# A change to a kernel

A Trainium2 kernel in raw Bass. Each change is traced through the code before it is run; then its result is given, and at the end why.

## The inputs

From the reference program:

~~~python
D_MODEL = 1024
BATCH = 1
SEQ = 1024
DEPTH = 1
CHUNK = 64
N_MEM = 256
EPS = 1e-6
NEG = -1e30
A_HEADS = 8
A_KV_HEADS = 2
A_HEAD_DIM = 64
A_WINDOW = 128
A_WIN_CHUNKS = A_WINDOW // CHUNK
A_WIDTH = A_HEADS * A_HEAD_DIM
B_HEADS = 4
B_QK_DIM = 64
B_V_DIM = 2 * B_QK_DIM
B_WIDTH = B_HEADS * B_V_DIM
B_QBLOCK = 128
M_HEADS = 4
M_HEAD_DIM = 128
M_WIDTH = M_HEADS * M_HEAD_DIM
MIX_WIDTH = A_WIDTH + B_WIDTH + M_WIDTH
IN_SIZES = [
    A_WIDTH,
    A_KV_HEADS * A_HEAD_DIM,
    A_KV_HEADS * A_HEAD_DIM,
    A_WIDTH,
    2 * B_HEADS * B_QK_DIM,
    2 * B_HEADS * B_QK_DIM,
    B_WIDTH,
    B_WIDTH,
    M_WIDTH,
    M_WIDTH,
]
IN_COLS = int(sum(IN_SIZES))
IN_SPLITS = [int(v) for v in np.cumsum(IN_SIZES)[:-1]]
kernel_name = "hybrid_swa_sink_diffattn_memxattn_block"
_drawn_inputs = setup_inputs
def setup_inputs(seed: int = 0) -> dict:
    key = jax.random.key(seed)
    ks = jax.random.split(key, 16)
    f32 = jnp.float32
    x = jax.random.normal(ks[0], (BATCH, SEQ, D_MODEL), f32)
    mem = jax.random.normal(ks[1], (BATCH, N_MEM, D_MODEL), f32)
    w_in = jax.random.normal(ks[2], (DEPTH, D_MODEL, IN_COLS), f32) * D_MODEL ** -0.5
    g_norm = 1.0 + 0.02 * jax.random.normal(ks[3], (DEPTH, D_MODEL), f32)
    a_sinks = 0.5 * jax.random.normal(ks[4], (DEPTH, A_HEADS), f32)
    b_lambda_q1 = 0.1 * jax.random.normal(ks[5], (DEPTH, B_QK_DIM), f32)
    b_lambda_k1 = 0.1 * jax.random.normal(ks[6], (DEPTH, B_QK_DIM), f32)
    b_lambda_q2 = 0.1 * jax.random.normal(ks[7], (DEPTH, B_QK_DIM), f32)
    b_lambda_k2 = 0.1 * jax.random.normal(ks[8], (DEPTH, B_QK_DIM), f32)
    b_subln_g = 1.0 + 0.02 * jax.random.normal(ks[9], (DEPTH, B_V_DIM), f32)
    g_mem = 1.0 + 0.02 * jax.random.normal(ks[10], (DEPTH, D_MODEL), f32)
    w_mem_kv = jax.random.normal(ks[11], (DEPTH, D_MODEL, 2 * M_WIDTH), f32) * D_MODEL ** -0.5
    w_out = jax.random.normal(ks[12], (DEPTH, MIX_WIDTH, D_MODEL), f32) * MIX_WIDTH ** -0.5
    g_final = 1.0 + 0.02 * jax.random.normal(ks[13], (D_MODEL,), f32)
    return {"x": x, "mem": mem, "w_in": w_in, "g_norm": g_norm, "a_sinks": a_sinks,
            "b_lambda_q1": b_lambda_q1, "b_lambda_k1": b_lambda_k1,
            "b_lambda_q2": b_lambda_q2, "b_lambda_k2": b_lambda_k2,
            "b_subln_g": b_subln_g, "g_mem": g_mem, "w_mem_kv": w_mem_kv,
            "w_out": w_out, "g_final": g_final}
def setup_inputs(seed=0):
    import zlib
    import numpy as np
    out = dict(_drawn_inputs(seed))
    spreads = {}
    factors = {'g_norm': 5.28,
     'a_sinks': 8.0,
     'b_lambda_q1': 8.0,
     'b_lambda_q2': 3.511,
     'b_lambda_k2': 5.393,
     'b_subln_g': 8.0,
     'g_mem': 8.0,
     'g_final': 2.741}
    for name, (base, spread) in spreads.items():
        noise = np.random.default_rng([zlib.crc32(name.encode()), seed]).standard_normal(out[name].shape)
        drawn = base * np.exp(spread * noise) if base else spread * noise
        out[name] = __import__('jax').numpy.asarray(drawn.astype(out[name].dtype))
    for name, factor in factors.items():
        out[name] = (out[name] * factor).astype(out[name].dtype)
    return out
~~~

## The kernel

This version passes the check below. Parts that the changes do not touch are left out, as marked.

~~~python
import concourse.bass as bass
from concourse import mybir
from contextlib import ExitStack
from math import prod
F32 = mybir.dt.float32
F32R = mybir.dt.float32r
ALU = mybir.AluOpType
ACT = mybir.ActivationFunctionType
AX = mybir.AxisListType
P = 128
SEQ, D, MEM = 1024, 1024, 256
KT = D // P
ST = SEQ // P
HALF = 512
EPS = 1e-6
CHUNK = 64
HEADS = 4
DK = 64
AQ, AK, AV, AG, BQ, BK, BV, BG, MQ, MG = 0, 512, 640, 768, 1280, 1792, 2304, 2816, 3328, 3840
# ... lines 20 to 22 left out
QK_SCALE = DK ** -0.5
M_SCALE = float(P) ** -0.5
MASKED = -1e30 * 2.0 ** 8
TILES = [("bk", BK, True), ("bq", BQ, True), ("bv", BV, False), ("aq", AQ, True),
         ("ag", AG, True), ("mq", MQ, False), ("mg", MG, False), ("bg", BG, False)]
NT = len(TILES)
BUSY = (32, 12, 16)
# ... lines 30 to 35 stand in the diff
    (2, 1, 1): [("b_combine", 1)],
    (2, 1, 3): [("b_spread", 0, 0)],
    (3, 0, 0): [("b_scores", 2, 0)],
    (3, 0, 1): [("b_scores", 3, 0), ("b_combine", 2)],
# ... lines 40 to 95 left out
S_AT = numbered(*S_UNITS)
# ... lines 97 to 106 left out
S_RING, T_RING, PT_RING = 3, 2, 2
assert NS % S_RING == 0 and NTB % T_RING == 0 and NPT % PT_RING == 0 and PRE_T % T_RING == 0
NMIX = len(PT_MIX)
def build(nc, x, mem, w_in, g_norm, a_sinks, lq1, lk1, lq2, lk2, subln_g, g_mem, w_mem_kv, w_out,
          g_final, y):
    mixed = nc.dram_tensor("mixed", (MIX_TILES * P, SEQ), F32).ap()
    x_rows = x.rearrange("b (t p) d -> p (b t) d", p=P)
    y_rows = y.rearrange("b (t p) d -> p (b t) d", p=P)
    mem_rows = mem.rearrange("b (t p) d -> p (b t) d", p=P)
    w_in_v = w_in.rearrange("l (k p) n -> p (l k) n", p=P)
    w_mem_v = w_mem_kv.rearrange("l (k p) n -> p (l k) n", p=P)
# ... lines 118 to 130 left out
    with ctx:
        def sem(name):
            return ctx.enter_context(nc.semaphore(name))
        w_raw = sb("w_raw", [P, 2, KT * P])
        w_hi = sb("w_hi", [P, 2, KT * P], F32R)
        w_lo = sb("w_lo", [P, 2, KT * P], F32R)
        gates = {g: sb(f"gate_{g}", [P, SEQ]) for g in "abm"}
        ident = sb("ident", [P, P])
# ... lines 139 to 145 left out
        ssq = small[:, 8:10]
# ... lines 147 to 166 left out
        k_lo = sb("k_lo", [P, 2, SEQ], F32R)
        v_hi = sb("v_hi", [P, ST, P], F32R)
        v_lo = sb("v_lo", [P, ST, P], F32R)
        x_hi = sb("x_hi", [P, KT, SEQ], F32R)
        x_lo = sb("x_lo", [P, KT, SEQ], F32R)
# ... lines 172 to 174 left out
        mk_raw = sb("mk_raw", [P, HEADS, MEM])
# ... lines 176 to 182 left out
        a_k = sb("a_k", [P, CHUNK + SEQ])
        a_v = sb("a_v", [P, 2 * ST, P])
# ... lines 185 to 195 left out
        mem_hi = q_b[:, :, :].rearrange("p a n -> p (a n)").rearrange("p (k n) -> p k n", k=KT)
        mem_lo = k_b[:, :, :].rearrange("p a n -> p (a n)").rearrange("p (k n) -> p k n", k=KT)
        mem_raw = [sb_over(f"mem_raw{n}", [P, D], begins["p_hi"] + n * D * 4, begins["mk_raw"]) for n in range(2)]
        rows_raw = [logits[:, 0, 0, :], logits[:, 0, 1, :]]
        rows = [logits[:, 1, 0, :], logits[:, 1, 1, :]]
        g_norm_b, g_mem_b, mv_t = gates["a"], gates["b"], gates["m"]
        av_t = b_out
# ... lines 203 to 209 left out
        wo_raw = [sb_over(f"wo_raw{j + 1}", [P, D], b + D * 4, b + WO)
                  for j, b in enumerate(wo_begins[:MIX_TILES - 1])]
        MIX = MIX_TILES * P * 4
        spread_end = begins["mk_raw"] + 2 * HEADS * MEM * 4
        mix_raw = [sb_over("mix_raw0", [P, MIX_TILES, P], spread_end - MIX, spread_end),
                   sb_over("mix_raw1", [P, MIX_TILES, P], begins["b_bias"], main_end)]
        mix_hi = [sb_over("mix_hi0", [P, MIX_TILES, P], begins["v_hi"], begins["x_hi"], F32R),
# ... lines 217 to 221 left out
        x_res = sb_over("x_res", [P, 2, D], rows_begin, begins["b_out"])
        y_row = sb_over("y_row", [P, 2, D], rows_begin + 2 * D * 4, begins["b_out"])
        y_sq = sb_over("y_sq", [P, D], rows_begin + 4 * D * 4, begins["b_out"])
        g_fin = sb_over("g_fin", [P, D], rows_begin + 5 * D * 4, begins["b_out"])
        assert main_end <= nc.sbuf_usable_end, main_end
        acc = ctx.enter_context(nc.psum_tensor("acc", [P, 2, HALF], F32))
        score = ctx.enter_context(nc.psum_tensor("score", [P, S_RING, HALF], F32))
        trans = ctx.enter_context(nc.psum_tensor("trans", [P, T_RING, HALF], F32))
        mixo = ctx.enter_context(nc.psum_tensor("mixo", [P, HALF], F32))
        y_acc = [score[:, 0, :], score[:, 1, :], trans[:, 0, :], trans[:, 1, :]]
# ... lines 232 to 237 stand in the diff
        gmem_full = sem("gmem_full")
        gnorm_full = sem("gnorm_full")
        rows_std = sem("rows_std")
        rows_sq = sem("rows_sq")
        mean_made = sem("mean_made")
        rows_inv = sem("rows_inv")
        rows_done = sem("rows_done")
        acc_full = sem("acc_full")
        acc_part = sem("acc_part")
        acc_free = sem("acc_free")
        t_full = sem("t_full")
        t_hi = sem("t_hi")
        t_free = sem("t_free")
# ... lines 251 to 269 left out
        mkv_hi = sem("mkv_hi")
# ... lines 271 to 285 left out
        const_made = sem("const_made")
        zeros_made = sem("zeros_made")
# ... lines 288 to 309 left out
        def at(number, h, per_turn, before=0):
            return h * per_turn + (before + number + 1)
        def raw_at(w, h):
            return h * (NT // 2 * 32) + 32 * ((PRE_TILES + w) // 2 + 1)
        @block.sync
        def _(sp):
            def load_tile(view, slot, cols, split):
                dst = w_raw[:, slot, :].rearrange("p (k n) -> p k n", k=KT)
                if split is not None:
                    for c in range(2):
                        sp.dma_start(dst[:, :, c * DK:(c + 1) * DK], view[:, :, bass.ds(cols + c * split, DK)])\
                          .then_inc(raw_full[slot], 16)
                else:
# ... lines 323 to 353 stand in the diff
                step = DK if two else P
                sp.wait_ge(w_lo_done, at(w - 2, h, NT, PRE_TILES))
                load_tile(w_in_v, w % 2, h * step + (col + (step if w >= NT else 0)), 4 * DK if two else None)
            def spill(g, h):
# ... lines 358 to 361 left out
                sp.dma_start(mixed_v[:, bass.ds(h * 3 + "abm".index(g), 1), :],
                             gates[g][:, :].rearrange("p (a n) -> p a n", a=1)).then_inc(spilled[g], 16)
            with sp.Fori(0, HEADS - 1) as h:
# ... lines 365 to 370 left out
            n_tiles = PRE_TILES + NT * HEADS
            def load_wo(j):
# ... lines 373 to 376 left out
                for c, row in enumerate((first, second)):
                    sp.dma_start(dst[c * DK:(c + 1) * DK, :], w_out_v[row:row + DK, :])\
                      .then_inc(wo_full[j - 1] if j else raw_full[0], 16)
            def load_mix(par, t, part):
                js, done = ((slice(0, 9), mix_full), (slice(9, 12), mix_last))[part]
                sp.dma_start(mix_raw[par][:, js, :], mixed_v[:, js, bass.ds(t * P, P)]).then_inc(done[par], 16)
            def load_residual(par, t):
                sp.dma_start(x_res[:, par:par + 1, :], x_rows[:, bass.ds(t, 1), :]).then_inc(res_full[par], 16)
            H = HEADS - 1
            sp.wait_ge(w_lo_done, n_tiles - 1)
# ... lines 387 to 399 left out
            sp.wait_ge(acc_full, PRE_ACC + 2 * NT * HEADS)
# ... lines 401 to 412 left out
            sp.wait_ge(t_free, PRE_T + NTB * HEADS)
# ... lines 414 to 417 left out
            sp.dma_start(g_fin[:, :], g_final.partition_broadcast(P)).then_inc(gfin_full, 16)
# ... lines 419 to 435 left out
            with sp.Fori(0, ST // 2 - 2) as n:
                next_pair(n + 1, (n * 4 + 7, n * 4 + 9))
            for par in range(2):
                store(par, ST // 2 - 1)
            for par in range(2):
                sp.wait_ge(stored[par], 16 * ST)
        @block.scalar
        def _(act):
            def take_w_hi(slot):
                for s in range(2):
                    cols = slice(s * HALF, (s + 1) * HALF)
                    act.activation(w_hi[:, slot, cols], w_raw[:, slot, cols], ACT.Copy).then_inc(w_hi_done, 1)
            def split_hi(n):
# ... lines 449 to 501 stand in the diff
                       .then_inc(mkv_hi, 1)
                    act.activation(mv_hi[:, :, :].rearrange("p a n -> p (a n)"),
                                   mv_raw[:, bass.ds(h, 1), :, :].rearrange("p h a n -> p (h a n)"), ACT.Copy)\
                       .then_inc(mkv_hi, 1)
                def weights(w):
                    slot = w % 2
                    act.wait_ge(raw_full[slot], raw_at(w, h))
                    act.wait_ge(acc_full, at(2 * w - 3, h, 2 * NT, PRE_ACC))
                    take_w_hi(slot)
                def evacuate(w, s):
                    name = TILES[w][0]
                    cols = slice(s * HALF, (s + 1) * HALF)
                    if name in ("bv", "aq"):
                        return
                    act.wait_ge(acc_full, at(2 * w + s, h, 2 * NT, PRE_ACC))
                    if name == "bk":
                        for c in range(2):
                            for half in range(2):
                                act.activation(k_b[half * DK:(half + 1) * DK, c, cols],
                                               acc[c * DK:(c + 1) * DK, s, :], ACT.Copy).then_inc(acc_part, 1)
                    elif name == "bq":
                        for c in range(2):
                            act.activation(q_b[c * DK:(c + 1) * DK, c, cols], acc[c * DK:(c + 1) * DK, s, :],
                                           ACT.Copy, scale=QK_SCALE).then_inc(acc_part, 1)
                    elif name == "mq":
                        act.wait_ge(s_full, at(S_AT[("b", 7, 1, 1)], h, NS))
                        act.activation(q_m_hi[:, cols], acc[:, s, :], ACT.Copy).then_inc(acc_part, 1)
                    else:
                        g = name[0]
                        act.wait_ge(spilled[g], h * 16)
                        act.activation(gates[g][:, cols], acc[:, s, :], ACT.Tanh, scale=0.5).then_inc(acc_part, 1)
                def b_scores(i, p):
# ... lines 534 to 536 left out
                    act.wait_ge(b_neg_made, at(i, h, ST))
                    for c in range(2):
                        act.activation(logits[:, i % 2, c, 0:width], logits[:, i % 2, c, 0:width], ACT.Exp,
                                       bias=b_neg[:, 2 * (i % 2) + c:2 * (i % 2) + c + 1],
                                       accum_out=b_sum[:, 2 * (i % 2) + c:2 * (i % 2) + c + 1])\
                           .then_inc(b_exp, 1)
                def take_hi(step, out):
                    bank = T_AT[step] % T_RING
                    act.wait_ge(t_full, at(T_AT[step], h, NTB, PRE_T))
                    act.activation(out, trans[:, bank, :], ACT.Copy).then_inc(t_hi, 1)
# ... lines 547 to 550 left out
                def p_slot_free(n):
                    if n < PT_RING:
                        act.wait_ge(pt_done, h * NMIX)
                        act.wait_ge(t_full, h * NTB + PRE_T)
# ... lines 555 to 558 left out
                    else:
                        act.wait_ge(t_full, at(T_AT[last], h, NTB, PRE_T))
# ... lines 561 to 564 left out
                def m_norm(m):
                    act.wait_ge(m_neg_made, at(m, h, 4))
                    bank = S_AT[("m", m)] % S_RING
                    if m > 0:
                        act.wait_ge(t_full, at(T_AT[("m_spread", m - 1)], h, NTB, PRE_T))
                    else:
                        act.wait_ge(t_full, h * NTB + PRE_T)
# ... lines 572 to 575 left out
                def a_scores(m):
                    act.wait_ge(a_off_made, at(m, h, 4))
                    for n in range(4):
                        act.activation(a_band[:, n, :], a_band[:, n, :], ACT.Exp, bias=a_neg[:, n:n + 1],
                                       accum_out=a_sum[:, n:n + 1])
# ... lines 581 to 612 left out
            def mix_hi_part(par, js, arrived, full):
                act.wait_ge(arrived[par], full)
                act.activation(mix_hi[par][:, js, :], mix_raw[par][:, js, :], ACT.Copy).then_inc(mix_hi_done, 1)
            def wo_hi_part(j):
                act.wait_ge(wo_full[j - 1], 32)
                act.activation(wo[j - 1][:, 0, :], wo_raw[j - 1][:, :], ACT.Copy).then_inc(wo_hi_done, 1)
            act.wait_ge(pt_done, at(PT_MIX[("b_spread", 3, 3)], HEADS - 1, NMIX))
            mix_hi_part(0, slice(0, 3), mix_full, 16)
            act.wait_ge(t_full, at(T_AT[("b_spread", 3, 3)], HEADS - 1, NTB, PRE_T))
# ... lines 622 to 632 left out
            def finish_row(par, z):
                for s in range(2):
                    cols = slice(s * HALF, (s + 1) * HALF)
                    act.wait_ge(y_added[par], z * 2 + (s + 1))
                    act.activation(y_sq[:, cols], y_row[:, par, cols], ACT.Square,
                                   accum_out=y_ssq[:, 2 * par + s:2 * par + s + 1]).then_inc(y_sqd, 1)
# ... lines 639 to 647 left out
            for par in range(2):
                finish_row(par, ST // 2 - 1)
        @block.gpsimd
        def _(pool):
            pool.memset(eps, EPS).then_inc(const_made, 1)
            pool.memset(ident[:, :], 0.0).then_inc(mask_made, 1)
            pool.wait_ge(mask_made, 1)
            pool.affine_select(out=ident[:, :], in_=ident[:, :], compare_op=ALU.not_equal, fill=1.0,
                               base=0, pattern=[[-1, P]], channel_multiplier=1).then_inc(const_made, 1)
            pool.memset(a_k[:, 0:CHUNK], 0.0).then_inc(const_made, 1)
            pool.iota(b_bias[:, :], [[1, SEQ + P]], base=-(SEQ - P), channel_multiplier=-1,
                      allow_small_or_imprecise_dtypes=True).then_inc(const_made, 1)
            pool.iota(a_bias[:, :, :, :], [[0, 4], [1, P]], base=-CHUNK, channel_multiplier=-1,
                      allow_small_or_imprecise_dtypes=True).then_inc(const_made, 1)
            def split_lo(slot, n):
                for s in range(2):
                    cols = slice(s * HALF, (s + 1) * HALF)
                    pool.wait_ge(w_hi_done, n + (s + 1))
                    last = pool.tensor_tensor(w_lo[:, slot, cols], w_raw[:, slot, cols],
# ... lines 667 to 677 stand in the diff
                    pool.wait_ge(mkv_hi, h * 2 + 2)
                    pool.tensor_tensor(mk_lo[:, :], mk_raw[:, bass.ds(h, 1), :].rearrange("p a n -> p (a n)"),
                                       mk_hi[:, :].bitcast(F32), ALU.subtract).then_inc(mkv_lo, 1)
                    pool.tensor_tensor(mv_lo[:, :, :].rearrange("p a n -> p (a n)"),
                                       mv_raw[:, bass.ds(h, 1), :, :].rearrange("p h a n -> p (h a n)"),
                                       mv_hi[:, :, :].rearrange("p a n -> p (a n)").bitcast(F32), ALU.subtract)\
                        .then_inc(mkv_lo, 1)
                def b_combine(i):
                    width = sum(n for _, n in b_pieces(i))
                    pool.wait_ge(b_inv_made, at(i, h, ST))
# ... lines 688 to 691 left out
                def m_norm(m):
                    pool.wait_ge(m_inv_made, at(m, h, 4))
                    pool.tensor_tensor(m_probs[:, :, :], m_probs[:, :, :],
                                       m_inv.rearrange("p (a n) -> p a n", n=1).broadcast_to([P, 2, MEM]), ALU.mult)\
                        .then_inc(m_ready, 1)
                def a_norm(m):
                    pool.wait_ge(a_inv_made, at(m, h, 4))
                    if m > 0:
                        pool.wait_ge(t_full, at(T_AT[("a_spread", m - 1)], h, NTB, PRE_T))
                    else:
                        pool.wait_ge(t_full, h * NTB + PRE_T)
# ... lines 703 to 705 left out
                def b_squares(s):
# ... lines 707 to 709 left out
                    pool.wait_ge(t_full, at(T_AT[("b_spread", 3, 3)], h, NTB, PRE_T))
# ... lines 711 to 729 left out
            def mix_lo_part(par, js, n):
                pool.wait_ge(mix_hi_done, n + 1)
                pool.tensor_tensor(mix_lo[par][:, js, :], mix_raw[par][:, js, :], mix_hi[par][:, js, :].bitcast(F32),
                                   ALU.subtract).then_inc(mix_lo_done, 1)
            pool.wait_ge(pt_done, NMIX * HEADS)
            pool.wait_ge(t_full, PRE_T + NTB * HEADS)
            for par in range(2):
                mix_lo_part(par, slice(0, 3), par)
            for j in range(1, POOL_WO + 1):
                pool.wait_ge(wo_hi_done, j)
                pool.tensor_tensor(wo[j - 1][:, 1, :], wo_raw[j - 1][:, :], wo[j - 1][:, 0, :].bitcast(F32),
                                   ALU.subtract).then_inc(wo_lo_first, 1)
# ... lines 742 to 744 left out
            with pool.Fori(0, ST // 2 - 1) as z:
                for par in range(2):
                    for p, js in enumerate((slice(0, 9), slice(9, 12))):
                        mix_lo_part(par, js, z * 4 + (6 + 2 * par + p))
        @block.vector
        def _(dve):
            steps = [0]
            def table(ins):
# ... lines 753 to 762 stand in the diff
                   .then_inc(mean_made, 1)
                dve.wait_ge(rows_std, r + 1)
                dve.reciprocal(rstd[:, one], std[:, one]).then_inc(rows_inv, 1)
                dve.wait_ge(mean_made, r + 1)
                dve.wait_ge(rows_inv, r * 4 + 1)
                dve.scalar_tensor_tensor(out=newton[:, one], in0=mean_sq[:, one], scalar=rstd[:, one],
                                         in1=rstd[:, one], op0=ALU.mult, op1=ALU.mult).then_inc(rows_inv, 1)
                dve.wait_ge(rows_inv, r * 4 + 2)
                dve.tensor_scalar(newton_by[:, one], newton[:, one], -0.5, 1.5, ALU.mult, ALU.add)\
                   .then_inc(rows_inv, 1)
                dve.wait_ge(rows_inv, r * 4 + 3)
                dve.tensor_tensor(rstd_fine[:, one], rstd[:, one], newton_by[:, one], ALU.mult).then_inc(rows_inv, 1)
# ... lines 775 to 822 stand in the diff
            table(dve.tensor_scalar(subln, subln, 0.5 * (1.0 - LAM_INIT), None, ALU.mult))
            dve.memset(ones[:, :].bitcast(F32), 1.0).then_inc(table_step, 1)
            steps[0] += 1
            dve.wait_ge(const_made, 5)
            table(dve.tensor_scalar(a_bias[CHUNK:P, :, :, :], a_bias[CHUNK:P, :, :, :], float(CHUNK), None, ALU.add))
            for t in (b_bias[:, :], a_bias[:, :, :, :].rearrange("p g t n -> p (g t n)")):
                table(dve.scalar_tensor_tensor(out=t, in0=t, scalar=-1.0, in1=t, op0=ALU.mult, op1=ALU.min))
            table(dve.tensor_scalar(a_bias[:, 1, :, :], a_bias[:, 1, :, :], 2.0 ** -4, None, ALU.mult))
            masks = [b_bias[0:CHUNK, SEQ - P + CHUNK:SEQ + P], b_bias[CHUNK:P, SEQ:SEQ + P],
# ... lines 832 to 844 stand in the diff
                    dve.tensor_scalar(b_bias[:, :], b_bias[:, :], 0.25, None, ALU.mult).then_inc(bias_made, 1)
                    dve.tensor_scalar(a_bias[:, :, :, :], a_bias[:, :, :, :], 0.5, None, ALU.mult)\
                       .then_inc(bias_made, 1)
                    dve.wait_ge(bias_made, h * 2 + 2)
# ... lines 849 to 852 left out
                for w, (name, _, _) in enumerate(TILES):
# ... lines 854 to 856 left out
                def evacuate(w, s):
                    name = TILES[w][0]
                    cols = slice(s * HALF, (s + 1) * HALF)
# ... lines 860 to 863 left out
                    else:
                        dve.wait_ge(acc_full, at(2 * w + s, h, 2 * NT, PRE_ACC))
# ... lines 866 to 888 left out
                    last.then_inc(acc_free, 1)
                def b_scores(i, p):
                    if p == 0 and i >= 2:
                        g = i // 2 - 1
                        dve.wait_ge(t_full, at(T_AT[("b_spread", g, g)], h, NTB, PRE_T))
                    elif p == 0:
                        dve.wait_ge(t_full, h * NTB + PRE_T)
                        dve.wait_ge(b_normed, h * 2)
                    if p == 0 and i >= 1:
                        dve.wait_ge(b_neg_made, at(i - 1, h, ST))
                    pieces = b_pieces(i)
                    a, n = pieces[p]
                    for c in range(2):
                        unit = S_AT[("b", i, p, c)]
                        dve.wait_ge(s_full, at(unit, h, NS))
                        dve.nop(nofuse=True)
                        rel = SEQ - P - i * P + a
                        dve.tensor_tensor_reduce(out=logits[:, i % 2, c, a:a + n],
                                                 in0=score[:, unit % S_RING, 0:n], in1=b_bias[:, rel:rel + n],
                                                 scale=1.0, scalar=-3e38, op0=ALU.add, op1=ALU.max,
                                                 accum_out=b_max[:, 2 * c + p:2 * c + p + 1])\
# ... lines 910 to 946 left out
                def m_scores(m):
                    unit = S_AT[("m", m)]
# ... lines 949 to 957 left out
                def a_scores(m):
                    dve.wait_ge(a_ready, at(m - 1, h, 4) if m else h * 4)
                    for g in range(2):
                        unit = S_AT[("a", m, g)]
# ... lines 962 to 1011 left out
                for s in HEAD:
# ... lines 1013 to 1020 left out
                    elif s[0] == "v_spread":
                        half = s[1]
# ... lines 1023 to 1050 left out
            dve.wait_ge(t_full, PRE_T + NTB * HEADS)
            dve.tensor_tensor(mix_lo[0][:, 3:9, :], mix_raw[0][:, 3:9, :], mix_hi[0][:, 3:9, :].bitcast(F32),
                              ALU.subtract).then_inc(mix_lo_mid, 1)
            for j in range(POOL_WO + 1, MIX_TILES):
                dve.wait_ge(wo_hi_done, j)
                dve.tensor_tensor(wo[j - 1][:, 1, :], wo_raw[j - 1][:, :],
                                  wo[j - 1][:, 0, :].bitcast(F32), ALU.subtract).then_inc(wo_lo_done, 1)
# ... lines 1058 to 1077 left out
            with dve.Fori(0, ST // 2) as z:
# ... lines 1079 to 1081 left out
        def _(pe):
            def product(out, a_hi, a_lo, b_hi, b_lo, start, stop):
                pe.matmul(out, a_hi, b_hi, start=start, stop=False, skip_group_check=True)
                pe.matmul(out, a_hi, b_lo, start=False, stop=False, skip_group_check=True)
                return pe.matmul(out, a_lo, b_hi, start=False, stop=stop, skip_group_check=True)
            def spread_rows(par, u):
                for k in range(4):
                    cols = slice((4 * u + k) * P, (4 * u + k + 1) * P)
                    last = pe.transpose(trans[:, u, k * P:(k + 1) * P], rows[par][:, cols], ident[:, :])
                last.then_inc(t_full, 1)
            def keep_busy(n):
                for _ in range(n):
# ... lines 1094 to 1153 stand in the diff
                    if n < S_RING:
                        pe.wait_ge(s_free_dve, h * len(S_BY_DVE))
                        pe.wait_ge(s_free_act, h * len(S_BY_ACT))
                    else:
# ... lines 1158 to 1163 left out
                def t_bank(step):
                    n = T_AT[step]
                    pe.wait_ge(t_free, at(n - T_RING, h, NTB, PRE_T))
                    return trans[:, n % T_RING, :]
                def o_bank(key):
                    n = O_AT[key]
                    pe.wait_ge(o_free, at(n - 1, h, NO) if n else h * NO)
                    return mixo[:, 0:MEM]
                def project_quarter(w, s, q):
                    if q == 0:
                        if s == 0:
                            pe.wait_ge(w_lo_done, at(w, h, NT, PRE_TILES))
                        pe.wait_ge(acc_free, at(2 * w + s - 2, h, 2 * NT, PRE_ACC))
                    for k in (2 * q, 2 * q + 1):
                        last = project(w, s, k)
                    if q == 3:
                        last.then_inc(acc_full, 1)
                def b_scores(i, p):
                    if i == 0:
                        pe.wait_ge(acc_free, at(3, h, 2 * NT, PRE_ACC))
# ... lines 1184 to 1191 left out
                def v_spread(half):
                    if half == 0:
                        pe.wait_ge(acc_free, at(5, h, 2 * NT, PRE_ACC))
# ... lines 1195 to 1198 left out
                    last.then_inc(t_full, 1)
                def b_spread(g, u):
                    if u == 0:
                        pe.wait_ge(b_ready, at(2 * g + 1, h, ST))
# ... lines 1203 to 1207 left out
                    last.then_inc(t_full, 1)
                def p_slot(step):
                    pe.wait_ge(t_free, at(T_AT[step], h, NTB, PRE_T))
                    return PT_AT[step] % PT_RING
                def b_mix(g, u):
                    if g == 0:
                        pe.wait_ge(t_free, at(T_AT[("v_spread", 1)], h, NTB, PRE_T))
# ... lines 1215 to 1221 left out
                def m_scores(m):
                    if m == 0:
                        pe.wait_ge(acc_free, at(11, h, 2 * NT, PRE_ACC))
# ... lines 1225 to 1366 left out
~~~

## The check

Each version is built for the chip and then run in the instruction-level simulator with its race detector on. The run must end, and the outputs must be finite and agree with the reference within bounds. A version can fail by a data race, a semaphore race, a deadlock, NaN or inf, wrong values, a read of memory that it has not written, or a refusal by the build. The simulator fills memory that was never written with NaN and refuses most reads of bytes that still belong to an earlier tile.

## Change 1, to the kernel above

~~~diff
--- before.py
+++ after.py
@@ -30,6 +30,8 @@
 PRE_TILES = 10
 PRE_ACC = 12
 PRE_T = 26
+MEM_TILES = 8
+ROWS = ST + MEM // P
 BETWEEN = {
     (2, 0, 2): [("b_scores", 0, 0)],
     (2, 0, 3): [("b_scores", 1, 0), ("b_combine", 0)],
@@ -232,6 +234,7 @@
         raw_full = [sem("raw_full0"), sem("raw_full1")]
         w_hi_done = sem("w_hi_done")
         w_lo_done = sem("w_lo_done")
+        w_lo_half = sem("w_lo_half")
         mem_full = [sem("mem_full0"), sem("mem_full1")]
         rows_full = [sem("rows_full0"), sem("rows_full1")]
         consts_full = sem("consts_full")
@@ -323,31 +326,38 @@
                     for c in range(2):
                         ks = slice(c * KT // 2, (c + 1) * KT // 2)
                         sp.dma_start(dst[:, ks, :], view[:, ks, bass.ds(cols, P)]).then_inc(raw_full[slot], 16)
-            sp.dma_start(mem_raw[0][:, :], mem_rows[:, 0, :]).then_inc(mem_full[0], 16)
-            sp.dma_start(g_mem_b[:, :], g_mem.partition_broadcast(P)[:, 0, :]).then_inc(gmem_full, 16)
-            sp.dma_start(mem_raw[1][:, :], mem_rows[:, 1, :]).then_inc(mem_full[1], 16)
-            load_tile(w_mem_v, 0, 0, None)
-            sp.dma_start(rows_raw[0], x_rows[:, 0, :]).then_inc(rows_full[0], 16)
+            def load_x(r):
+                sp.dma_start(rows_raw[r % 2], x_rows[:, r, :]).then_inc(rows_full[r % 2], 16)
+            def load_mem_tile(m):
+                load_tile(w_mem_v, m % 2, (m * P + 4 * P) if m < 4 else (m - 4) * P, None)
+            load_x(0)
+            load_x(1)
             sp.dma_start(g_norm_b[:, :], g_norm.partition_broadcast(P)[:, 0, :]).then_inc(gnorm_full, 16)
-            load_tile(w_mem_v, 1, 4 * P, None)
-            sp.dma_start(rows_raw[1], x_rows[:, 1, :]).then_inc(rows_full[1], 16)
+            load_tile(w_in_v, 0, AV, None)
+            for r in (2, 3):
+                sp.wait_ge(rows_done, r - 1)
+                load_x(r)
+            load_tile(w_in_v, 1, AK, None)
+            for r in (4, 5):
+                sp.wait_ge(rows_done, r - 1)
+                load_x(r)
             for j, v in enumerate((lq1, lk1, lq2, lk2)):
                 sp.dma_start(lam_in[:, j, :], v.partition_broadcast(P)[:, 0, :]).then_inc(consts_full, 16)
             sp.dma_start(sink_in, a_sinks.partition_broadcast(P)[:, 0, :]).then_inc(consts_full, 16)
             sp.dma_start(subln, subln_g.rearrange("l p -> p l")).then_inc(consts_full, 16)
-            with sp.Fori(0, 3) as q:
-                for par in range(2):
-                    sp.wait_ge(w_lo_done, q * 2 + par + 1)
-                    load_tile(w_mem_v, par, q * P + (P + 4 * P * par), None)
-                    sp.wait_ge(rows_done, q * 2 + par + 3)
-                    row = x_rows[:, bass.ds(q * 2 + (par + 2), 1), :].rearrange("p a n -> p (a n)")
-                    sp.dma_start(rows_raw[par], row)\
-                      .then_inc(rows_full[par], 16)
-            for par, col in enumerate((AV, AK)):
-                sp.wait_ge(w_lo_done, 7 + par)
-                load_tile(w_in_v, par, col, None)
+            for r in (6, 7):
+                sp.wait_ge(rows_done, r - 1)
+                load_x(r)
+            for par in range(2):
+                sp.dma_start(mem_raw[par][:, :], mem_rows[:, par, :]).then_inc(mem_full[par], 16)
+            sp.dma_start(g_mem_b[:, :], g_mem.partition_broadcast(P)[:, 0, :]).then_inc(gmem_full, 16)
+            for m in range(MEM_TILES):
+                sp.wait_ge(w_lo_done, m + 1)
+                sp.wait_ge(w_lo_half, m + 1)
+                load_mem_tile(m)
             for w in range(2):
                 sp.wait_ge(w_lo_done, PRE_TILES - 1 + w)
+                sp.wait_ge(w_lo_half, PRE_TILES - 1 + w)
                 load_tile(w_in_v, w, TILES[w][1], 4 * DK)
             def load_head_tile(w, h):
                 name, col, two = TILES[w % NT]
@@ -449,53 +459,43 @@
                 slot = n % 2
                 act.wait_ge(raw_full[slot], 32 * (n // 2 + 1))
                 if n >= 2:
-                    act.wait_ge(acc_full, n - 1 if n < PRE_TILES else n)
+                    act.wait_ge(acc_full, n + 1)
                 take_w_hi(slot)
-            def row_stats(raw, par, full, done_before, r):
-                act.wait_ge(*full)
-                if done_before is not None:
-                    act.wait_ge(t_full, done_before)
-                act.activation(rows[par], raw[par][:, 0:D], ACT.Square, accum_out=ssq[:, par:par + 1])\
-                   .then_inc(rows_sq, 1)
+            def row_stats(r):
+                par = r % 2
+                raw = rows_raw[par] if r < ST else mem_raw[par]
+                act.wait_ge(*((rows_full[par], 16 * (r // 2 + 1)) if r < ST else (mem_full[par], 16)))
+                if r >= 2:
+                    act.wait_ge(t_full, 2 * r - 2)
+                act.activation(rows[par], raw[:, 0:D], ACT.Square, accum_out=ssq[:, par:par + 1]).then_inc(rows_sq, 1)
                 act.wait_ge(rows_sq, r + 1)
                 act.activation(std[:, par:par + 1], ssq[:, par:par + 1], ACT.Sqrt, bias=eps, scale=1.0 / D)\
                    .then_inc(rows_std, 1)
+            def rows_hi(r):
+                for u in range(2):
+                    act.wait_ge(t_full, 2 * r + u + 1)
+                    out = x_hi[:, 4 * u:4 * u + 4, r * P:(r + 1) * P] if r < ST else \
+                        mem_hi[:, 4 * u:4 * u + 4, (r - ST) * P:(r - ST + 1) * P]
+                    act.activation(out, trans[:, u, :].rearrange("p (k n) -> p k n", k=4), ACT.Copy).then_inc(t_hi, 1)
             act.wait_ge(const_made, 1)
             act.activation(std[:, 0:1], eps, ACT.Sqrt)
-            for par in range(2):
-                row_stats(mem_raw, par, (mem_full[par], 16), None, par)
-            split_hi(0)
-            for par in range(2):
-                for u in range(2):
-                    act.wait_ge(t_full, 2 * par + u + 1)
-                    act.activation(mem_hi[:, 4 * u:4 * u + 4, par * P:(par + 1) * P],
-                                   trans[:, u, :].rearrange("p (k n) -> p k n", k=4), ACT.Copy).then_inc(t_hi, 1)
-            row_stats(rows_raw, 0, (rows_full[0], 16), 2, 2)
-            def prologue_step(q, par, more=True):
-                n = 1 - par
-                act.wait_ge(raw_full[n], (q * 32 + 32) if par == 0 else (q * 32 + 64))
-                act.wait_ge(acc_full, q * 2 + par)
-                take_w_hi(n)
-                if more:
-                    row_stats(rows_raw, n, (rows_full[n], q * 16 + (16 + 16 * par)), q * 4 + (4 + 2 * par),
-                              q * 2 + (par + 3))
-                for u in range(2):
-                    act.wait_ge(t_full, q * 4 + (5 + 2 * par + u))
-                    act.activation(x_hi[:, 4 * u:4 * u + 4, bass.ds(q * 2 * P + par * P, P)],
-                                   trans[:, u, :].rearrange("p (k n) -> p k n", k=4), ACT.Copy)\
-                       .then_inc(t_hi, 1)
-            with act.Fori(0, 3) as q:
-                for par in range(2):
-                    prologue_step(q, par)
-            prologue_step(3, 0)
-            prologue_step(3, 1, more=False)
+            row_stats(0)
+            row_stats(1)
+            for r in range(ROWS):
+                rows_hi(r)
+                if r < 2:
+                    split_hi(r)
+                if r + 2 < ROWS:
+                    row_stats(r + 2)
+            for n in range(2, PRE_TILES - 1):
+                split_hi(n)
             act.wait_ge(table_step, 2)
             act.activation(lam_exps, lam_sums, ACT.Exp).then_inc(lam_exp, 1)
             split_hi(9)
             split_hi(10)
             with act.Fori(0, HEADS) as h:
                 def start():
-                    act.wait_ge(t_free, 22)
+                    act.wait_ge(t_free, PRE_T)
                     act.wait_ge(s_full, h * NS)
                     act.wait_ge(pt_done, h * NMIX)
                     act.activation(mk_hi[:, :], mk_raw[:, bass.ds(h, 1), :].rearrange("p a n -> p (a n)"), ACT.Copy)\
@@ -667,11 +667,10 @@
                                               w_hi[:, slot, cols].bitcast(F32), ALU.subtract)
                 last.then_inc(w_lo_done, 1)
             pool.memset(av_t[:, 0:CHUNK], 0.0).then_inc(const_made, 1)
-            split_lo(0, 0)
-            with pool.Fori(0, 4) as q:
-                for par in range(2):
-                    split_lo(1 - par, q * 4 + 2 * (1 + par))
-            split_lo(1, 2 * 9)
+            for n in range(PRE_TILES):
+                pool.wait_ge(w_hi_done, 2 * n + 1)
+                pool.tensor_tensor(w_lo[:, n % 2, 0:HALF], w_raw[:, n % 2, 0:HALF],
+                                   w_hi[:, n % 2, 0:HALF].bitcast(F32), ALU.subtract).then_inc(w_lo_done, 1)
             split_lo(0, 2 * 10)
             with pool.Fori(0, HEADS) as h:
                 def start():
@@ -753,10 +752,10 @@
                 steps[0] += 1
                 ins.then_inc(table_step, 1)
                 dve.wait_ge(table_step, steps[0])
-            for c in range(2):
-                dve.memset(k_lo[(1 - c) * DK:(2 - c) * DK, c, :].bitcast(F32), 0.0).then_inc(zeros_made, 1)
-            dve.wait_ge(gmem_full, 16)
-            def normalise(raw, par, gain, r):
+            dve.memset(k_lo[:, :, :].bitcast(F32), 0.0).then_inc(zeros_made, 1)
+            def normalise(r):
+                par = r % 2
+                raw, gain = (rows_raw, g_norm_b) if r < ST else (mem_raw, g_mem_b)
                 one = slice(par, par + 1)
                 dve.wait_ge(rows_sq, r + 1)
                 dve.tensor_scalar(mean_sq[:, one], ssq[:, one], 1.0 / D, EPS, ALU.mult, ALU.add)\
@@ -775,48 +774,71 @@
                 dve.wait_ge(rows_inv, r * 4 + 4)
                 dve.scalar_tensor_tensor(out=rows[par], in0=raw[par][:, 0:D], scalar=rstd_fine[:, one],
                                          in1=gain[:, :], op0=ALU.mult, op1=ALU.mult).then_inc(rows_done, 1)
-            for par in range(2):
-                normalise(mem_raw, par, g_mem_b, par)
-            for par in range(2):
+            def rows_lo(r):
                 for u in range(2):
-                    dve.wait_ge(t_hi, 2 * par + u + 1)
-                    out = slice(4 * u, 4 * u + 4), slice(par * P, (par + 1) * P)
-                    dve.tensor_tensor(mem_lo[:, out[0], out[1]], trans[:, u, :].rearrange("p (k n) -> p k n", k=4),
-                                      mem_hi[:, out[0], out[1]].bitcast(F32), ALU.subtract).then_inc(t_free, 1)
+                    dve.wait_ge(t_hi, 2 * r + u + 1)
+                    ks, cols = slice(4 * u, 4 * u + 4), slice((r % ST) * P, (r % ST + 1) * P)
+                    lo, hi = (x_lo, x_hi) if r < ST else (mem_lo, mem_hi)
+                    dve.tensor_tensor(lo[:, ks, cols], trans[:, u, :].rearrange("p (k n) -> p k n", k=4),
+                                      hi[:, ks, cols].bitcast(F32), ALU.subtract).then_inc(t_free, 1)
+            def second_lo(n):
+                dve.wait_ge(w_hi_done, 2 * n + 2)
+                dve.tensor_tensor(w_lo[:, n % 2, HALF:2 * HALF], w_raw[:, n % 2, HALF:2 * HALF],
+                                  w_hi[:, n % 2, HALF:2 * HALF].bitcast(F32), ALU.subtract).then_inc(w_lo_half, 1)
+            def take_av(s):
+                dve.wait_ge(acc_full, 2 * s + 1)
+                dve.tensor_copy(av_t[:, CHUNK + s * HALF:CHUNK + (s + 1) * HALF], acc[:, 0, :]).then_inc(acc_free, 1)
+            def take_ak(s):
+                dve.wait_ge(acc_full, 2 * s + 2)
+                dve.tensor_copy(a_k[:, CHUNK + s * HALF:CHUNK + (s + 1) * HALF], acc[:, 1, :]).then_inc(acc_free, 1)
+            def take_mem(m):
+                dve.wait_ge(acc_full, 4 + m + 1)
+                out = mv_t[:, m * MEM:(m + 1) * MEM] if m < 4 else mk_raw[:, m - 4, :]
+                dve.tensor_copy(out, acc[:, m % 2, 0:MEM]).then_inc(acc_free, 1)
             dve.wait_ge(gnorm_full, 16)
-            normalise(rows_raw, 0, g_norm_b, 2)
-            def prologue_step(q, par, more=True):
-                dve.wait_ge(acc_full, q * 2 + (par + 1))
-                out = mk_raw[:, bass.ds(q, 1), :].rearrange("p a n -> p (a n)") if par == 0 else \
-                    mv_t[:, bass.ds(q * MEM, MEM)]
-                dve.tensor_copy(out, acc[:, par, 0:MEM]).then_inc(acc_free, 1)
-                if more:
-                    normalise(rows_raw, 1 - par, g_norm_b, q * 2 + (3 + par))
-                for u in range(2):
-                    dve.wait_ge(t_hi, q * 4 + (5 + 2 * par + u))
-                    cols = bass.ds(q * 2 * P + par * P, P)
-                    dve.tensor_tensor(x_lo[:, 4 * u:4 * u + 4, cols],
-                                      trans[:, u, :].rearrange("p (k n) -> p k n", k=4),
-                                      x_hi[:, 4 * u:4 * u + 4, cols].bitcast(F32), ALU.subtract)\
-                       .then_inc(t_free, 1)
-            with dve.Fori(0, 3) as q:
-                for par in range(2):
-                    prologue_step(q, par)
-            prologue_step(3, 0)
-            prologue_step(3, 1, more=False)
+            normalise(0)
+            normalise(1)
+            for r in range(ROWS):
+                rows_lo(r)
+                if r < 2:
+                    second_lo(r)
+                if r == ST - 2:
+                    dve.wait_ge(gmem_full, 16)
+                if r + 2 < ROWS:
+                    normalise(r + 2)
+                if r == 4:
+                    take_av(0)
+                    take_ak(0)
+                if r == ST:
+                    take_av(1)
+                    second_lo(2)
+            take_ak(1)
+            second_lo(3)
+            for m in range(2):
+                take_mem(m)
+                second_lo(4 + m)
+            for v in range(4):
+                dve.wait_ge(t_full, 2 * ROWS + v + 1)
+                dve.tensor_copy(a_v[:, 4 * v:4 * v + 4, :].rearrange("p c n -> p (c n)"), trans[:, v % 2, :])\
+                   .then_inc(t_free, 1)
+                if v < 2:
+                    take_mem(2 + v)
+                    second_lo(6 + v)
             dve.wait_ge(consts_full, 96)
             table(dve.tensor_tensor(lam_prod, lam_in[:, 0:4:2, :], lam_in[:, 1:4:2, :], ALU.mult))
             table(dve.reduce_sum(lam_sums, lam_prod, AX.X))
             for i in range(2):
                 table(dve.tensor_copy(sinks.rearrange("p (t g i) -> p t g i", t=4, g=2)[:, :, :, i],
                                       sink_in.rearrange("p (g t) -> p t g", g=2)))
-            for s in range(2):
-                dve.wait_ge(acc_full, 9 + s)
-                dve.tensor_copy(av_t[:, CHUNK + s * HALF:CHUNK + (s + 1) * HALF], acc[:, s, :]).then_inc(acc_free, 1)
+            for m in range(4, 6):
+                take_mem(m)
+                second_lo(4 + m)
             for v in range(2):
-                dve.wait_ge(t_full, 21 + v)
+                dve.wait_ge(t_full, 2 * ROWS + 5 + v)
                 dve.tensor_copy(mv_raw[:, 2 * v:2 * v + 2, :, :].rearrange("p h a n -> p (h a n)"), trans[:, v, :])\
                    .then_inc(t_free, 1)
+            for m in range(6, MEM_TILES):
+                take_mem(m)
             dve.wait_ge(lam_exp, 1)
             table(dve.tensor_tensor(neg_lam, lam_exps[:, 1:2], lam_exps[:, 0:1], ALU.subtract))
             table(dve.tensor_scalar(neg_lam, neg_lam, -LAM_INIT, None, ALU.add))
@@ -832,13 +854,6 @@
                      a_bias[0:CHUNK, :, 0, 0:CHUNK]]
             for m in masks:
                 table(dve.memset(m, MASKED))
-            for s in range(2):
-                dve.wait_ge(acc_full, 11 + s)
-                dve.tensor_copy(a_k[:, CHUNK + s * HALF:CHUNK + (s + 1) * HALF], acc[:, s, :]).then_inc(acc_free, 1)
-            for v in range(4):
-                dve.wait_ge(t_full, 23 + v)
-                dve.tensor_copy(a_v[:, 4 * v:4 * v + 4, :].rearrange("p c n -> p (c n)"), trans[:, v % 2, :])\
-                   .then_inc(t_free, 1)
             with dve.Fori(0, HEADS) as h:
                 def start():
                     dve.wait_ge(s_free_dve, h * len(S_BY_DVE))
@@ -1094,60 +1109,82 @@
                     pe.transpose(score[:, 0, 0:P], ident[:, :], ident[:, :])
             pe.wait_ge(const_made, 2)
             keep_busy(BUSY[0])
-            for par in range(2):
-                if par == 1:
-                    keep_busy(BUSY[1])
-                pe.wait_ge(rows_done, par + 1)
+            def spread(r):
+                pe.wait_ge(rows_done, r + 1)
                 for u in range(2):
-                    if par:
-                        pe.wait_ge(t_free, u + 1)
-                    spread_rows(par, u)
+                    if r:
+                        pe.wait_ge(t_free, 2 * r + u - 1)
+                    spread_rows(r % 2, u)
+            def project_rows(n, r):
+                cols = slice(r * MEM, (r + 1) * MEM)
+                half = slice((r % 2) * MEM, (r % 2 + 1) * MEM)
+                if r == 0:
+                    pe.wait_ge(w_lo_done, n + 1)
+                    pe.wait_ge(w_lo_half, n + 1)
+                if r == 2:
+                    pe.wait_ge(acc_free, n + 1)
+                for k in range(KT):
+                    w = slice(k * P, (k + 1) * P)
+                    last = product(acc[:, n, half], w_hi[:, n, w], w_lo[:, n, w], x_hi[:, k, cols], x_lo[:, k, cols],
+                                   k == 0, k == KT - 1)
+                if r % 2:
+                    last.then_inc(acc_full, 1)
+            def project_mem(m):
+                n = 2 + m
+                pe.wait_ge(w_lo_done, n + 1)
+                pe.wait_ge(w_lo_half, n + 1)
+                pe.wait_ge(acc_free, m + 3)
+                for k in range(KT):
+                    w = slice(k * P, (k + 1) * P)
+                    last = product(acc[:, m % 2, 0:MEM], w_hi[:, n % 2, w], w_lo[:, n % 2, w], mem_hi[:, k, :],
+                                   mem_lo[:, k, :], k == 0, k == KT - 1)
+                last.then_inc(acc_full, 1)
+            def av_spread(v):
+                pe.wait_ge(t_free, 2 * ROWS + v - 1)
+                for b in range(4):
+                    c = 4 * v + b
+                    last = pe.transpose(trans[:, v % 2, b * P:(b + 1) * P], av_t[:, c * CHUNK:c * CHUNK + P],
+                                        ident[:, :])
+                last.then_inc(t_full, 1)
+            def mv_spread(v):
+                pe.wait_ge(t_free, 2 * ROWS + 4 + v - 1)
+                for b in range(4):
+                    last = pe.transpose(trans[:, v, b * P:(b + 1) * P],
+                                        mv_t[:, (4 * v + b) * P:(4 * v + b + 1) * P], ident[:, :])
+                last.then_inc(t_full, 1)
+            spread(0)
+            keep_busy(BUSY[1])
+            spread(1)
             keep_busy(BUSY[2])
-            pe.wait_ge(t_free, 4)
-            with pe.Fori(0, 4) as q:
-                for par in range(2):
-                    pe.wait_ge(w_lo_done, q * 2 + (par + 1))
-                    pe.wait_ge(acc_free, q * 2)
-                    for k in range(KT):
-                        w = slice(k * P, (k + 1) * P)
-                        last = product(acc[:, par, 0:MEM], w_hi[:, par, w], w_lo[:, par, w], mem_hi[:, k, :],
-                                       mem_lo[:, k, :], k == 0, k == KT - 1)
-                    last.then_inc(acc_full, 1)
-                    pe.wait_ge(rows_done, q * 2 + (par + 3))
-                    for u in range(2):
-                        pe.wait_ge(t_free, q * 4 + (2 * par + u + 3))
-                        spread_rows(par, u)
+            for r in range(4):
+                pe.wait_ge(t_free, 4 * r + 4)
+                for n in range(2):
+                    project_rows(n, r)
+                    spread(2 * r + 2 + n)
+            pe.wait_ge(t_free, 2 * ROWS)
+            for m in range(2):
+                project_mem(m)
+            pe.wait_ge(const_made, 6)
+            pe.wait_ge(acc_free, 3)
+            av_spread(0)
+            project_mem(2)
+            av_spread(1)
+            project_mem(3)
+            av_spread(2)
+            av_spread(3)
+            project_mem(4)
+            pe.wait_ge(acc_free, 8)
+            project_mem(5)
+            mv_spread(0)
+            mv_spread(1)
+            project_mem(6)
+            project_mem(7)
+            pe.wait_ge(zeros_made, 1)
             def project(w, s, k):
                 tile = slice(k * P, (k + 1) * P)
                 cols = slice(s * HALF, (s + 1) * HALF)
                 return product(acc[:, s, :], w_hi[:, w % 2, tile], w_lo[:, w % 2, tile], x_hi[:, k, cols],
                                x_lo[:, k, cols], k == 0, k == KT - 1)
-            for n in (8, 9):
-                pe.wait_ge(w_lo_done, n + 1)
-                for s in range(2):
-                    unit = 8 + 2 * (n - 8) + s
-                    pe.wait_ge(acc_free, unit - 1)
-                    pe.wait_ge(t_free, 12 + 8 * s)
-                    for k in range(KT):
-                        last = project(n, s, k)
-                    last.then_inc(acc_full, 1)
-                if n == 8:
-                    for v in range(2):
-                        pe.wait_ge(t_free, 19 + v)
-                        for b in range(4):
-                            last = pe.transpose(trans[:, v, b * P:(b + 1) * P],
-                                                mv_t[:, (4 * v + b) * P:(4 * v + b + 1) * P], ident[:, :])
-                        last.then_inc(t_full, 1)
-            pe.wait_ge(const_made, 6)
-            pe.wait_ge(zeros_made, 2)
-            pe.wait_ge(acc_free, 10)
-            for v in range(4):
-                pe.wait_ge(t_free, 21 + v)
-                for b in range(4):
-                    c = 4 * v + b
-                    last = pe.transpose(trans[:, v % 2, b * P:(b + 1) * P], av_t[:, c * CHUNK:c * CHUNK + P],
-                                        ident[:, :])
-                last.then_inc(t_full, 1)
             with pe.Fori(0, HEADS) as h:
                 def s_bank(key):
                     n = S_AT[key]
~~~

### Trace

1. Hunks in order.
   - Constants: `MEM_TILES = 8`, `ROWS = 10`.
   - New semaphore `w_lo_half`.
   - SP: x rows 0 and 1 load first, then AV into slot 0 and AK into slot 1 among the other x rows, then mem rows, then eight mem weight tiles.
   - ACT: `split_hi` waits on a new `acc_full` value; `row_stats` and `rows_hi` run over ten rows; `start` waits for `t_free` 26.
   - Pool: takes the first half of each `w_lo`.
   - DVE: one memset over `k_lo`; new `rows_lo`, `second_lo`, `take_*`; the `a_k`/`a_v` block moves earlier.
   - PE: new prologue on `acc` and `trans`; `zeros_made` wait drops to 1.

2. Weight slots. Tile n is AV (0), AK (1), or mem m = n-2. `load_mem_tile(m)` overwrites slot m%2, which holds tile m, after `w_lo_done` and `w_lo_half` both reach m+1. Pool increments `w_lo_done` once per tile. DVE calls `second_lo` for 0, 1, 2, 3, then 4 and 5, 6 and 7, 8 and 9: ten calls in ascending order. Both readers of `w_raw` besides ACT are therefore covered, and ACT precedes both through `w_hi_done`. Head tile w=0 waits for 9 on both, w=1 for 10. Each slot receives 6 loads of 32, which matches `32 * (n // 2 + 1)` for n=10 (192) and `raw_at(1, 0)` = 192.

3. Can `w_hi` be overwritten while PE reads it? PE increments `acc_full` at r=1 for AV, AK (1, 2), at r=3 (3, 4), then mem m gives 5+m. Tile n needs tile n-2 finished: n=2 needs 3, n=3 needs 4, n=4 needs mem 0 = 5, n=10 needs mem 6 = 11. `act.wait_ge(acc_full, n + 1)` gives each exactly. Pool and DVE write `w_lo` only after the matching `w_hi_done` (2n+1, 2n+2), so they inherit that order. The total is 12 = `PRE_ACC`.

4. `acc` banks. DVE frees in the order av0, ak0, av1, ak1, mem 0 to 7, again 12. `project_rows(n, 2)` waits n+1: bank 0 needs av0 (1), bank 1 needs ak0 (2). `project_mem(m)` waits m+3: m=0 needs av1 (3), m=1 ak1 (4), m=7 mem 5 (10). The head's first two units wait for `at(-2..)` = 11 and 12, which are mem 6 and mem 7. Takes wait 1, 2, 3, 4, then 5+m, matching the increments.

5. Does r=1's start into columns 256..511 harm r=0's finished half? The Trainium skill on PSUM says the start flag clears written bits over the bank and leaves data; r=0's group is already complete at k=7, and nothing accumulates there afterwards. DVE reads the bank only after `acc_full` from the odd r, so no matmul shares it then. The sums stand.

6. `trans` banks. `spread(r)` waits 2r+u-1, the free count of row r-1 in bank u. `av_spread(v)` waits 19+v: v=0 needs row 9 u=0 (19), v=2 needs av 0 (21). `mv_spread(v)` waits 23+v, after av 2+v. `t_full` runs 20 rows, 21..24, 25..26; DVE waits use `2 * ROWS + v + 1` and `2 * ROWS + 5 + v`, the same numbers. Total 26 = `PRE_T`. ACT's reads come before `t_hi`, which DVE awaits before freeing.

7. Row buffers. `load_x(r)` waits `rows_done` r-1, so normalise(r-2) has read `rows_raw`; ACT's square preceded it. `row_stats(r)` overwrites `rows[par]`, `ssq`, `std` after `t_full` 2r-2, when row r-2 is transposed, hence normalised. For r=8, 9 it reads `mem_raw` after `mem_full` 16, and DVE waits `gmem_full` before normalise(8). `mem_hi`/`mem_lo` columns use r-8. All ten rows are free before `project_mem(0)`: `pe.wait_ge(t_free, 2 * ROWS)`. x columns for `project_rows(., r)` need rows 2r, 2r+1, i.e. 4r+4, as waited.

8. A deadlock in the early part? ACT `split_hi(1)` needs AK, issued after `rows_done` 2; DVE normalises rows 0 and 1 before any `second_lo`. `second_lo(0)` needs `split_hi(0)`, which needs row 0 spread and AV, both free of DVE beyond normalise(0). PE's `spread(1)` needs `t_free` 2, from `rows_lo(0)`, which precedes `second_lo(0)`. At r=4 DVE waits `acc_full` 1 and 2: PE reaches `project_rows(., 1)` after `t_free` 8 (rows 0..3, done). At r=8 `take_av(1)` waits 3, issued before `spread(8)`. `second_lo(2)` waits `split_hi(2)`, which ACT reaches after `rows_hi(9)`; `spread(9)` needs `t_free` 18, already supplied by `rows_lo(8)`. It closes.

9. The late part. PE: mem0, mem1, av0, mem2, av1, mem3, av2, av3, mem4, mem5, mv0, mv1, mem6, mem7. mem4 needs `acc_free` 7 and half 7; DVE gives take_mem(2), `second_lo(6)` at v=0, needing only av0. mem5 needs half 8, after av1 and mem3. mem6 needs half 9: `second_lo(8)` follows take_mem(4) and two table groups. ACT's `table_step` 2 wait precedes `split_hi(9)`; DVE reaches step 2 before take_mem(4). mv copies need PE past mem5, which needs nothing after `second_lo(7)`. No cycle.

10. Contents. AV, AK land at offset `CHUNK`; `av_spread` reads up to 960+128 = 1088 after `acc_free` 3, which includes both AV halves, and `const_made` 6 covers the zero chunk. Mem m<4 uses columns 512+128m (V) into `mv_t`, m>=4 uses K columns into `mk_raw`, the pairing of the removed code. `mv_spread` runs after `acc_free` 8, i.e. mem 3.

11. Removed tail: after the DVE tables no `acc_free` or `t_free` now follows before the loop. Who reads `ones`, `neg_lam`, `sinks` elsewhere? Visible consumers such as `b_combine` wait for DVE increments made inside the head loop (`b_inv_made`), later on the same queue. `mk_raw[0]` is take_mem(4), before `t_free` 26; heads 2 and 3 come after `acc_free` 12 has passed PE and reached ACT through `acc_full`. Readers of `ones` lie in omitted lines.

12. The wider `k_lo` memset also covers halves written later. PE waits `zeros_made` 1 before head matmuls, and DVE's later writes follow their `acc_full`, so order holds. `q_b`/`k_b`, holding `mem_hi`/`mem_lo` until mem 7, are rewritten only after `acc_full` 13 or more, later on the PE queue; matmuls complete in program order by the skill's TensorE page. `mem_raw` lives longer, in a range whose other users are later buffers; the allocation lines of `p_hi` and `p_lo` are omitted.

13. No new operand breaks a rule: Pool works only on SBUF, DVE takes one PSUM input per subtraction. The riskiest change is splitting `w_lo` between Pool and DVE, and it is closed by `pe.wait_ge(w_lo_half, n + 1)` with the paired SP wait. The forecast is that the version passes, with a residue of doubt about tables and overlays in unseen lines.

Verdict before the run: it passes the check (chance of passing: 88 in 100).

### Result

The version passed the check. It also gave the right result on a Trainium2 chip.

## Why change 1 passed

A near version failed with a data race:

~~~text
RaceCondition: Single-core race (core 0)
READ(mv_raw_72) without proper synchronization with prior op WRITE(mv_raw_72) which is DVE instruction #110, but this READ is only synchronized with DVE instructions through #107.
Prior Instruction I-1626 : DVE TensorCopy wait:S[t_full]>=25 out=[dt.float32@mv_raw_72_set:[[1024, 128], [1, 512]]] in=[dt.float32@trans_set:[[1024, 128], [1, 512]]]  update:S[t_free]++1
Current Instruction I-689 : ACT Activation out=[dt.float32r@mv_hi_75_set:[[256, 128], [1, 256]]] in=[dt.float32@mv_raw_72_set:R[Activation_tmp_687][[1024, 128], [1, 256]], 0, 1, 0] func=ActivationFunctionType.Copy  update:S[mkv_hi]++1
~~~

From that version to this one:

~~~diff
--- before.py
+++ after.py
@@ -496,5 +496,5 @@
             with act.Fori(0, HEADS) as h:
                 def start():
-                    act.wait_ge(t_free, 22)
+                    act.wait_ge(t_free, PRE_T)
                     act.wait_ge(s_full, h * NS)
                     act.wait_ge(pt_done, h * NMIX)
~~~

The place where this could most easily break is the ACT block `start`, which reads `mv_raw` into `mv_hi`. In the kernel before the change, DVE made the two `mv_raw` copies after `t_full` 21 and 22, and they raised `t_free` to 22; `act.wait_ge(t_free, 22)` covered them. The change puts the four `a_v` copies first, as 21 to 24, and the `mv_raw` copies as 25 and 26 (`2 * ROWS + 5 + v`). In this version `act.wait_ge(t_free, PRE_T)` waits for 26, the last of them.

The near version kept 22, which the second `a_v` copy already meets. Its message names the pair: the write is I-1626, DVE #110, with `wait:S[t_full]>=25`, the first `mv_raw` copy; the read is I-689, the `mv_hi` activation, ordered only through #107. Likely #107 is `second_lo(8)`: `take_mem(5)`, `second_lo(9)` and the copy follow it, and SP's wait on `w_lo_half` 9 orders it before the load that `split_hi(10)` awaits.

The rule, from the code and the message, is that a wait must count up to the write it guards. That the near version would read stale values on a chip was not run. This version also gave the right result on a chip.

The trace in hindsight. The deciding fact stands in step 6, which recounts `t_full` as "21..24, 25..26" with total 26, and step 1 notes that `start` waits for 26. Neither step ties the count to ACT's read of `mv_raw`; step 11 uses it only for `mk_raw`, so the real risk closed by implication. Step 13 names the `w_lo` split as riskiest; the near version's failure was at `start`.

Step 9 is false in "needing only av0": `take_mem(2)` waits `acc_full` 7, from mem 2, and `second_lo(6)` waits `w_hi_done` 14. Both come without a cycle, so its conclusion stands.

Steps 11 and 12 left consumers of `ones` and the `mem_raw` overlay to omitted lines; the pass shows no fault there in that run.

To carry over. When copies that share one counting semaphore are reordered, find each wait with a literal count on it and recount which copy that value now reaches, here `mv_raw` at 25 and 26 against a wait for 22.
